# A change to a kernel

A Trainium2 kernel in Tile for eight cores. Each change is traced through the code before it is run; then its result is given, and at the end why.

## The inputs

From the reference program:

~~~python
D_MODEL = 1024
BATCH = 1
SEQ = 1024
DEPTH = 1
CTX_LEN = 256
GRID_W = 64
ATTN_HEADS = 4
ATTN_HEAD_DIM = 64
ATTN_V_DIM = 2 * ATTN_HEAD_DIM
ATTN_QK_W = ATTN_HEADS * 2 * ATTN_HEAD_DIM
ATTN_V_W = ATTN_HEADS * ATTN_V_DIM
CONV_W = 512
CONV_K = 3
MIX_W = ATTN_V_W + CONV_W
PROJ_W = 2 * ATTN_QK_W + ATTN_V_W + 3 * CONV_W
Q_BLOCK = 128
ROPE_BASE = 10000.0
ROT_AXIS = ATTN_HEAD_DIM // 2
N_EXPERTS = 16
CAP_FACTOR = 2
D_EXPERT = 1024
EPS = 1e-6
kernel_name = "hybrid_diffattn_shortconv_ecmoe_dit"
_drawn_inputs = setup_float32
def setup_float32(seed: int = 0) -> dict:
    key = jax.random.key(0)
    ks = jax.random.split(key, 24)
    f32 = jnp.float32
    nrm = lambda k, shape, s: jax.random.normal(k, shape, f32) * s
    gain = lambda k: 1.0 + 0.05 * jax.random.normal(k, (DEPTH, D_MODEL), f32)
    return {
        "x": nrm(ks[0], (BATCH, SEQ, D_MODEL), 1.0),
        "c": nrm(ks[1], (BATCH, D_MODEL), 1.0),
        "ctx": nrm(ks[2], (BATCH, CTX_LEN, D_MODEL), 1.0),
        "c_ctx": nrm(ks[3], (D_MODEL,), 1.0),
        "w_ada": nrm(ks[4], (DEPTH, D_MODEL, 6 * D_MODEL), 0.5 * D_MODEL ** -0.5),
        "b_ada": nrm(ks[5], (DEPTH, 6 * D_MODEL), 0.01),
        "norm_pre_mix": gain(ks[6]),
        "norm_post_mix": gain(ks[7]),
        "norm_pre_ffn": gain(ks[8]),
        "norm_post_ffn": gain(ks[9]),
        "w_in": nrm(ks[10], (DEPTH, D_MODEL, PROJ_W), D_MODEL ** -0.5),
        "conv_w": nrm(ks[11], (DEPTH, CONV_K, CONV_W), CONV_K ** -0.5),
        "lambda_q1": nrm(ks[12], (DEPTH, ATTN_HEAD_DIM), 0.1),
        "lambda_k1": nrm(ks[13], (DEPTH, ATTN_HEAD_DIM), 0.1),
        "lambda_q2": nrm(ks[14], (DEPTH, ATTN_HEAD_DIM), 0.1),
        "lambda_k2": nrm(ks[15], (DEPTH, ATTN_HEAD_DIM), 0.1),
        "subln_g": 1.0 + 0.05 * jax.random.normal(ks[16], (DEPTH, ATTN_V_DIM), f32),
        "w_out": nrm(ks[17], (DEPTH, MIX_W, D_MODEL), MIX_W ** -0.5),
        "w_router": nrm(ks[18], (DEPTH, D_MODEL, N_EXPERTS), D_MODEL ** -0.5),
        "w_gate": nrm(ks[19], (DEPTH, N_EXPERTS, D_MODEL, D_EXPERT), D_MODEL ** -0.5),
        "w_up": nrm(ks[20], (DEPTH, N_EXPERTS, D_MODEL, D_EXPERT), D_MODEL ** -0.5),
        "w_down": nrm(ks[21], (DEPTH, N_EXPERTS, D_EXPERT, D_MODEL), D_EXPERT ** -0.5),
    }
def setup_float32(seed=0):
    import zlib
    import numpy as np
    out = dict(_drawn_inputs(seed))
    spreads = {}
    factors = {'norm_post_ffn': 3.813,
     'lambda_q1': 2.726,
     'lambda_q2': 8.0,
     'lambda_k2': 3.059,
     'subln_g': 3.413}
    for name, (base, spread) in spreads.items():
        noise = np.random.default_rng([zlib.crc32(name.encode()), seed]).standard_normal(out[name].shape)
        drawn = base * np.exp(spread * noise) if base else spread * noise
        out[name] = __import__('jax').numpy.asarray(drawn.astype(out[name].dtype))
    for name, factor in factors.items():
        out[name] = (out[name] * factor).astype(out[name].dtype)
    return out
def setup_inputs():
    return {k: jnp.asarray(v).astype(jnp.bfloat16) for k, v in setup_float32(0).items()}
~~~

## The kernel

This version passes the check below. Parts that the changes do not touch are left out, as marked.

~~~python
import math
import numpy as np
from concourse.libnrt import PhysicalAddress
from concourse.replica_groups import get_dma_mask_from_physical, logical_to_physical_core_id
from concourse import mybir, bass
dt = mybir.dt
AX = mybir.AxisListType.X
ALU = mybir.AluOpType
AF = mybir.ActivationFunctionType
BF, FH, F32 = dt.bfloat16, dt.float16, dt.float32
M8 = ("core_a", "core_b", "hbm")
M4 = ("core_a", "core_b")
EPS = 1e-6
def input_shard_spec():
    return {
        "w_gate": (None, M8, None, None),
        "w_up": (None, M8, None, None),
        "w_down": (None, M8, None, None),
        "w_ada": (None, None, M8),
        "b_ada": (None, M8),
        "conv_w": (None, None, M4),
    }
def _consts():
    p = np.arange(128)
    ident = np.eye(128)
    R = np.zeros((128, 128))
# ... lines 27 to 33 left out
    iota = np.tile(np.arange(128) - 1000.0, (128, 1))
# ... lines 35 to 38 left out
    c16 = np.concatenate([ident, R, tri, ones, iota, mask, np.tile(np.array([0.0, 1.0, 1.0, 0.0]), (128, 1))], 1).astype(np.float16)
    rows = 16
    row = np.repeat(np.arange(rows), 64).astype(np.float64)
    col = np.tile(np.arange(64), rows).astype(np.float64)
# ... lines 43 to 48 left out
    E = np.zeros((48, 16, 128))
# ... lines 50 to 53 left out
def kernel(tc, ins, outs):
    nc = tc.nc
    out = outs[0]
    G = [list(range(8))]
    V, S, P, T, D = nc.vector, nc.scalar, nc.gpsimd, nc.tensor, nc.sync
# ... lines 59 to 62 left out
    def after(late, early):
        tc.add_manual_dep(late.ins, early.ins.name, mybir.DependencyInfo(mybir.DependencyClass.Sync, mybir.DependencyReason.DATA),
                          reason="issue order")
# ... lines 66 to 68 left out
    with tc.sbuf_pool(name="sb", bufs=1) as sb, tc.sbuf_pool(name="wk", bufs=2) as wk, \
            tc.psum_pool(name="pa", bufs=2) as pa, tc.psum_pool(name="pb", bufs=2) as pb, \
            tc.psum_pool(name="pc", bufs=2) as pc:
        def A(name):
            return pa.tile([128, 1024], F32, name=name, tag="a")
        def B(name):
            return pb.tile([128, 512], F32, name=name, tag="b")
        def C(name):
            return pc.tile([128, 512], F32, name=name, tag="c")
        vec = sb.tile([32, 128], BF, name="vec")
        V.memset(vec[:], 0.0)
        s2t = sb.tile([128, 8192], BF, name="s2t", tag="s2")
        wada = s2t[:, 0:6144].rearrange("p (k n) -> p k n", k=8)
        xcT = s2t[:, 6144:8192].rearrange("p (k n) -> p k n", k=8)
        c16 = sb.tile([128, 648], FH, name="c16")
        S.preload_act_table_set("silu_and_others")
        S.dma_start(out=vec[0:8, :], in_=ins["c"][0, :].rearrange("(k p) -> k p", p=128))
        S.dma_start(out=vec[8:16, :], in_=ins["c_ctx"][:].rearrange("(k p) -> k p", p=128))
        S.dma_start(out=vec[16:22, :], in_=ins["b_ada"][0, :].rearrange("(k p) -> k p", p=128))
        S.dma_start(out=vec[22:30, :], in_=ins["norm_pre_mix"][0, :].rearrange("(k p) -> k p", p=128))
        D.dma_start(out=c16[:, 0:128], in_=c16_d[:, 0:128])
# ... lines 90 to 92 left out
        xown = sb.tile([128, 1024], BF, name="xown")
        D.dma_start(out=xown[:], in_=ins["x"][0, bass.ds(pid * 128, 128), :])
        for k in range(4, 8, 2):
            D.dma_start(out=wada[:, k:k + 2], in_=wsrc[:, k:k + 2])
        vecb = sb.tile([32, 128], BF, name="vecb")
        P.memset(vecb[:], 0.0)
        def load_vecb():
            D.dma_start(out=vecb[0:8, :], in_=ins["norm_pre_ffn"][0, :].rearrange("(k p) -> k p", p=128))
            D.dma_start(out=vecb[8:9, :], in_=ins["subln_g"][:, :])
            D.dma_start(out=vecb[9:17, :], in_=ins["norm_post_mix"][0, :].rearrange("(k p) -> k p", p=128))
            D.dma_start(out=vecb[17:25, :], in_=ins["norm_post_ffn"][0, :].rearrange("(k p) -> k p", p=128))
            D.dma_start(out=vecb[25:28, :], in_=ins["conv_w"][0, :, :])
        lam4 = sb.tile([128, 4, 64], BF, name="lam4")
        xn = sb.tile([128, 10, 1024], BF, name="xn", tag="s1")
        wraw = sb.tile([128, 8, 6, 128], BF, name="wraw", tag="s3")
        wi = ins["w_in"][0].rearrange("(k p) (s n) -> p k s n", p=128, n=512)
        def load_x(i):
            return D.dma_start(out=xn[:, i:i + 2], in_=ins["x"][0, i * 128:(i + 2) * 128, :].rearrange("(i p) d -> p i d", p=128))
        def load_w(s):
            return D.dma_start(out=wraw[:, :, s, :], in_=wi[:, :, s, bass.ds(h * 128, 128)])
# ... lines 113 to 117 left out
        cs = sb.tile([128, 2, 1088], FH, name="cs", tag="cmp")
        D.dma_start(out=cs[:, :, 0:1024], in_=cs_d[:, :, :])
        load_w(0)
        D.dma_start(out=c16[:, 128:256], in_=c16_d[:, 128:256])
        D.dma_start(out=xn[:, 8:10], in_=ins["ctx"][0].rearrange("(i p) d -> p i d", p=128))
# ... lines 123 to 129 left out
        e48 = sb.tile([48, 256], FH, name="e48")
        D.dma_start(out=e48[:], in_=e48_d[:, bass.ds(pid * 256, 256)])
        wr = sb.tile([128, 8, 16], BF, name="wr")
        D.dma_start(out=wr[:], in_=ins["w_router"][0].rearrange("(k p) e -> p k e", p=128))
        wo = sb.tile([128, 8, 1024], BF, name="wo", tag="s7")
# ... lines 135 to 138 left out
        def load_experts(group, gate=None):
            for nm, e, k0, k1 in group:
                if (nm, e) not in wts:
                    lst, tag = {"w_gate": (wg, (None, "s3")), "w_up": (wu, (None, "s4")), "w_down": (wd, ("s2", "s5"))}[nm]
                    wts[nm, e] = sb.tile([128, 8, 1024], BF, name=f"{nm}{e}", tag=tag[e] or f"{nm}{e}")
# ... lines 144 to 153 left out
        ones_t = sb.tile([128, 128], FH, name="ones_t")
# ... lines 155 to 157 left out
        identb = sb.tile([128, 128], BF, name="identb")
        V.tensor_copy(identb[:], ident)
        epst = sb.tile([128, 1], F32, name="epst")
        V.memset(epst[:], EPS)
        onesb = sb.tile([128, 1], BF, name="onesb")
        P.memset(onesb[:], 1.0)
        def rms_rstd(dst, ms, w=1):
            m = sb.tile([128, w], F32, name=f"ms{nc_[0]}")
            nc_[0] += 1
            S.activation(m[:], ms, AF.Ln, bias=epst[:])
            return S.activation(dst, m[:], AF.Exp, scale=-0.5)
        nc_ = [0]
        def warm(n, rhs=None):
            pw = A("pw")
            for i in range(n):
                i_ = T.matmul(pw[:, 0:512], lhsT=identb[:], rhs=xn[:, 0, 0:512] if rhs is None else rhs, start=True, stop=True)
            return i_
# ... lines 175 to 177 left out
        csil = sb.tile([128, 2, 8], FH, name="csil")
# ... lines 179 to 183 left out
        cols = sb.tile([128, 64], F32, name="cols")
# ... lines 185 to 193 left out
        pay = sb.tile([128, 14], F32, name="pay")
        V.memset(pay[:, 13:14], 0.0)
        junk = sb.tile([128, 1024], BF, name="junk")
        S.activation(junk[:], xown[:], AF.Square, scale=1 / 32, accum_out=pay[:, 12:13])
        V.tensor_tensor(pay[:, 0:12].rearrange("p (j v) -> p j v", v=2), pm[:, 0:12].rearrange("p (j v) -> p j v", v=2),
                        cols[:, 16:22].unsqueeze(2).broadcast_to([128, 6, 2]), op=ALU.add)
        modr = sb.tile([128, 8, 14], F32, name="modr")
        with tc.collective(replica_groups=G, shared_outs=[modr[:]], sems=1) as cc:
            inc = cc.remote_dma_broadcast_einops(modr[:], pay[:], remote_sem=cc.sems[0], repeat="R p f -> S p R f")
            cc.wait_inc(cc.sems[0], inc, acquire=[modr[:]])
        xT = sb.tile([128, 8, 1092], BF, name="xT", tag="s4")
        P.memset(xT[:, :, 0:1], 0.0)
        P.memset(xT[:, :, 1025:1092], 0.0)
        xps = {}
        def xpose(i):
            pt = B(f"xt{i}") if i % 2 == 0 or i > 7 else C(f"xt{i}")
            xps[i] = pt[:].bitcast(BF).rearrange("p (k t) -> p k t", k=8)
            for k in range(8):
                T.transpose(xps[i][:, k, :], xn[:, i, k * 128:(k + 1) * 128], identb[:])
        def xevac(i):
            dst = xT[:, :, 1 + i * 128:1 + (i + 1) * 128] if i < 8 else xcT[:, :, (i - 8) * 128:(i - 7) * 128]
            if i % 2 == 0:
                V.tensor_copy(dst, xps[i])
            else:
                S.copy(dst, xps[i])
        s5t = sb.tile([128, 8192], FH, name="s5t", tag="s5")
        wp = s5t[:, 0:6144].rearrange("p (s k n) -> p s k n", k=8, s=6)
        wc = s5t[:, 6144:8192].rearrange("p (s k n) -> p s k n", k=8, s=2)
        wr2 = wraw[:].rearrange("p k s n -> p s k n")
        def scale_pool(dst, src, v, halves=2):
            for a_ in range(halves):
                n_ = dst.shape[1] // halves
                ks = slice(a_ * n_, (a_ + 1) * n_)
                i_ = P.tensor_tensor(dst[:, ks], src[:, ks], s1[:, ks, v:v + 1].broadcast_to([128, n_, 128]), op=ALU.mult)
                if pscale:
                    after(i_, pscale[-1])
                pscale.append(i_)
        def scale_w1(s, v=0, E=V):
            for k in range(8):
                dst = wp[:, s, k] if v == 0 else wc[:, s - 1, k]
                if E is S:
                    i_ = S.activation(dst, wr2[:, s, k], AF.Copy, scale=s1[:, k, v:v + 1])
                    if i_q:
                        after(i_, i_q[0])
# ... lines 238 to 244 left out
        bias = sb.tile([128, 12], F32, name="bias")
        def bias_cols(secs):
            pbias = B("pbias")
            for s in secs:
                for k in range(8):
                    T.matmul(pbias[:, 2 * s:2 * s + 2], lhsT=wr2[:, s, k], rhs=shv[:, k, :],
                             start=s == secs[0] and k == 0, stop=k == 7, skip_group_check=True)
            lo, hi = 2 * min(secs), 2 * max(secs) + 2
            def done():
                V.tensor_copy(bias[:, lo:hi], pbias[:, lo:hi])
            return done
        def view(t_, off, w):
            return t_[:, bass.ds(off, 1024)].rearrange("p (c t) -> p c t", t=128)[:, :, 0:w]
        P0 = par * 64
        mod = sb.tile([128, 8, 12], F32, name="mod")
        mv = mod[:].rearrange("p r (j v) -> p (r j) v", v=2)
        ss = sb.tile([128, 10], F32, name="ss")
        rstd = sb.tile([128, 10], F32, name="rstd")
        s1 = sb.tile([128, 8, 2], F32, name="s1v")
        shv = sb.tile([128, 8, 2], FH, name="shv")
        shb = sb.tile([128, 2, 128], FH, name="shb", tag="OT")
        drstd = sb.tile([128, 10, 128], FH, name="drstd", tag="ds2")
        rsb = sb.tile([128, 1348], FH, name="rsb", tag="hte0")
        csr = sb.tile([128, 2, 1088], FH, name="csr", tag="csr")
# ... lines 269 to 272 left out
        kT = [sb.tile([128, 1280], FH, name="kA", tag="kt"), sb.tile([128, 1280], FH, name="kB", tag="yb")]
        qT = [sb.tile([128, 512], FH, name="qA"), sb.tile([128, 512], FH, name="qB")]
        for m in range(2):
            P.memset(kT[m][64 - m * 64:128 - m * 64, :], -64.0)
        ab = sb.tile([128, 2, 1024], FH, name="ab", tag="t4y")
        abq = sb.tile([128, 2, 8, 64], FH, name="abq", tag="abq")
        btk = sb.tile([128, 2, 1024], FH, name="btk", tag="t4h")
        btq = sb.tile([128, 2, 8, 64], FH, name="btq", tag="sl0")
        def angles(hf):
            sl = slice(hf * 512, (hf + 1) * 512)
            for a_ in range(2):
                V.tensor_tensor(ab[:, a_, sl], pks[hf][:, 0:512], csr[:, a_, sl], op=ALU.mult)
        pks = []
        def proj_k(hf):
            pks.append(A("pk"))
            for k in range(8):
                T.matmul(pks[hf][:, 0:512], lhsT=wp[:, 1, k], rhs=xT[:, k, 1 + hf * 512:1 + (hf + 1) * 512],
                         start=k == 0, stop=k == 7)
        def rotate(dst, bt, ab_):
            pr = C("pr")
            for n_, (l_, r_) in enumerate(((ident, bt[0]), (Rm, bt[1]), (ident, ab_[0]), (Rm, ab_[1]))):
                T.matmul(pr[:], lhsT=l_, rhs=r_, start=n_ == 0, stop=n_ == 3)
            for m in range(2):
                i_ = S.copy(dst[m], pr[m * 64:m * 64 + 64, :])
            return i_
        ET = mybir.EngineType
        with tc.manual_schedule(engines={ET.PE, ET.Activation, ET.DVE}):
            xpose(0)
            xpose(1)
# ... lines 302 to 305 left out
            V.scalar_tensor_tensor(s1[:], mv[:, 8:16, :], 1.0, cols[:, 22:30].unsqueeze(2).broadcast_to([128, 8, 2]),
                                   op0=ALU.add, op1=ALU.mult)
            V.tensor_copy(shv[:], mv[:, 0:8, :])
            scale_w1(1)
# ... lines 310 to 319 left out
            for hf in range(2):
                T.matmul(px[:, hf * 512:(hf + 1) * 512], lhsT=ones,
                         rhs=drstd[:, hf * 4:(hf + 1) * 4].rearrange("p i t -> p (i t)"), start=True, stop=True)
            S.copy(rsb[:, 1:1025], px[:])
            xpose(5)
            xevac(4)
# ... lines 326 to 342 left out
            for i in range(2):
                S.activation(junk[:], xn[:, 8 + i], AF.Square, scale=1 / 32, accum_out=ss[:, 8 + i:9 + i])
            rms_rstd(rstd[:, 8:10], ss[:, 8:10], 2)
            scale_w1(1, 1, S)
# ... lines 347 to 372 left out
        sh2 = sb.tile([128, 8], F32, name="sh2v")
        P.tensor_copy(sh2[:], mv[:, 24:32, 0])
        PT = sb.tile([128, 2, 5, 1024], FH, name="PT", tag="s1")
        mxp = [sb.tile([128, 128], BF, name=f"mxp{qh}") for qh in range(2)]
        mx3 = [sb.tile([128, 4, 3], F32, name=f"mx3{qh}") for qh in range(2)]
        for t_ in mxp:
            P.memset(t_[:], 0.0)
        def rowmax(qh, pi, ql):
            n0, n1 = ((0, 512), (512, 1024), (1024, 1280))[pi]
            qt = qh * 2 + ql
            ps = A("ps1")
            for m in range(2):
                r0 = m * 64
                i_ = T.matmul(ps[:, m * 512:m * 512 + n1 - n0], lhsT=qT[m][r0:r0 + 64, qt * 128:(qt + 1) * 128], rhs=kT[m][r0:r0 + 64, n0:n1],
                         start=True, stop=True)
            V.reduce_max(mx3[qh][:, ql:4:2, pi], ps[:].rearrange("p (m x) -> p m x", m=2)[:, :, 0:n1 - n0], axis=AX)
            return i_
        def maxcols(qh):
            for m in range(2):
                V.reduce_max(mxp[qh][:, 64 - m * 64 + 2 * qh:64 - m * 64 + 2 * qh + 2], mx3[qh][:, 2 * m:2 * m + 2, :], axis=AX)
        def maxrows(qh):
            pmt = B("pmt")
            pmtb = pmt[:].bitcast(BF)[:, 0:128]
            T.transpose(pmtb, mxp[qh][:], identb[:])
            for m in range(2):
                hs = slice(64 - m * 64, 128 - m * 64)
                V.tensor_tensor(qT[m][hs, qh * 256:(qh + 1) * 256].rearrange("p (a b) -> p a b", a=2),
                                pmtb[hs, :].unsqueeze(1).broadcast_to([64, 2, 128]),
                                mask[hs, 2 * qh:2 * qh + 2].unsqueeze(2).broadcast_to([64, 2, 128]), op=ALU.mult)
        pos_, o1s, so, ro = {}, {}, {}, {}
        def scores(qh, kp):
            st = A("st")
            for k2 in range(2):
                kt = kp * 2 + k2
                for m in range(2):
                    T.matmul(st[:, m * 512 + k2 * 256:m * 512 + (k2 + 1) * 256], lhsT=kT[m][:, kt * 128:(kt + 1) * 128],
                             rhs=qT[m][:, qh * 256:(qh + 1) * 256], start=True, stop=True)
            S.activation(PT[:, qh, kp], st[:], AF.Exp, scale=0.125)
        def values(qh, kp):
            if kp == 0:
                pos_[qh] = [C("po"), C("po")]
            for k2 in range(2):
                kt = kp * 2 + k2
                for ql in range(2):
                    for m in range(2):
                        off = m * 512 + k2 * 256 + ql * 128
                        T.matmul(pos_[qh][ql][:, m * 256:m * 256 + 129], lhsT=PT[:, qh, kp, off:off + 128], rhs=vv[:, vidx[kt], 0:129],
                                 start=kt == 0 and m == 0, stop=kt == 9, skip_group_check=True)
        def combine_maps(qh):
            so[qh] = sb.tile([128, 2], F32, name=f"so{qh}")
            ro[qh] = sb.tile([128, 2], F32, name=f"ro{qh}")
            o1s[qh] = []
            rcs = [sb.tile([128, 2], F32, name=f"rc{qh}{ql}") for ql in range(2)]
            o0s = []
            for ql in range(2):
                p_ = pos_[qh][ql]
                V.reciprocal(rcs[ql][:], p_[:].rearrange("p (m f) -> p m f", m=2)[:, :, 128])
                o0 = wk.tile([128, 128], F32, name="o0", tag="o0")
                o0s.append(o0)
                if qh == 1:
                    S.activation(o0[:], p_[:, 0:128], AF.Copy, scale=rcs[ql][:, 0:1])
                else:
                    V.tensor_scalar(o0[:], p_[:, 0:128], rcs[ql][:, 0:1], None, op0=ALU.mult)
            for ql in range(2):
                V.tensor_scalar(rcs[ql][:, 1:2], rcs[ql][:, 1:2], nlam[:], None, op0=ALU.mult)
            for ql in range(2):
                o1 = sb.tile([128, 128], F32, name=f"o1{qh}{ql}", tag=f"o1t{ql}")
                V.scalar_tensor_tensor(o1[:], pos_[qh][ql][:, 256:384], rcs[ql][:, 1:2], o0s[ql][:], op0=ALU.mult, op1=ALU.add)
                o1s[qh].append(o1)
        def subln_a(qh):
            for ql in range(2):
                S.activation(junk[:, 0:128], o1s[qh][ql][:], AF.Square, scale=128 ** -0.5, accum_out=so[qh][:, ql:ql + 1])
            rms_rstd(ro[qh][:], so[qh][:], 2)
        def subln_b(qh):
            ons = []
            for ql in range(2):
                on = wk.tile([128, 128], FH, name="on", tag="on")
                V.tensor_scalar(on[:], o1s[qh][ql][:], ro[qh][:, ql:ql + 1], None, op0=ALU.mult)
                ons.append(on)
            pot = B("pot")
            poth = pot[:].bitcast(FH)[:, 0:256]
            for ql in range(2):
                tail_pe.append(T.transpose(poth[:, ql * 128:(ql + 1) * 128], ons[ql][:], ident))
            V.tensor_scalar(snd[:, 4 * qh:4 * qh + 4, 0, :], poth.rearrange("p (c t) -> p c t", t=64), sg[:], None, op0=ALU.mult)
        tail_pe = []
        bvb = sb.tile([128, 2, 128], FH, name="bvb", tag="wk2")
        vsrc = sb.tile([128, 5, 130], FH, name="vsrc", tag="snd")
        snd = sb.tile([128, 8, 2, 64], FH, name="snd", tag="snd")
        P.memset(vsrc[:, :, 128:130], 1.0)
        rown = sb.tile([128, 5], F32, name="rown")
        P.tensor_copy(rown[:, 0:4], rstd[:, bass.ds(par * 4, 4)])
        P.tensor_copy(rown[:, 4:5], rstd[:, bass.ds(par + 8, 1)])
        vall = sb.tile([128, 8, 650], FH, name="vall", tag="w_up0")
        vv = sb.tile([128, 10, 130], FH, name="vv", tag="sl1")
        vidx = [0, 1, 2, 3, 5, 6, 7, 8, 4, 9]
        def value_bias():
            pbv = C("pbv")
            T.matmul(pbv[:, 0:256], lhsT=ones, rhs=shb[:].rearrange("p a b -> p (a b)"), start=True, stop=True)
            S.copy(bvb[:].rearrange("p a b -> p (a b)"), pbv[:, 0:256])
        def value_rows(i):
            pvv = C("pvv")
            for k in range(8):
                if i < 4:
                    T.matmul(pvv[:, 0:128], lhsT=xT[:, k, bass.ds(par * 512 + 1 + i * 128, 128)], rhs=wp[:, 2, k], start=k == 0, stop=k == 7)
                else:
                    T.matmul(pvv[:, 0:128], lhsT=xcT[:, k, bass.ds(par * 128, 128)], rhs=wc[:, 1, k], start=k == 0, stop=k == 7)
            S.activation(vsrc[:, i, 0:128], pvv[:, 0:128], AF.Copy, scale=rown[:, i:i + 1])
            if i:
                i_add.append(add_bias(i))
        def add_bias(i):
            return P.tensor_tensor(vsrc[:, i, 0:128], vsrc[:, i, 0:128], bvb[:, 0 if i < 4 else 1], op=ALU.add)
        def value_exchange():
            with tc.collective(replica_groups=G, shared_outs=[vall[:]], sems=1) as cc:
                inc = cc.remote_dma_broadcast_einops(vall[:], vsrc[:].rearrange("p a b -> p (a b)"), remote_sem=cc.sems[0],
                                                     repeat="R p f -> S p R f")
                cc.wait_inc(cc.sems[0], inc, acquire=[vall[:]])
        gx = sb.tile([128, 4, 8, 66], FH, name="gx", tag="t4h")
        gcn, xcn, gbn, uu = gx[:, 0], gx[:, 1], gx[:, 2, :, 0:64], gx[:, 3]
        def conv_gx(s, dstt, hf):
            pg = B("pg")
            pg3 = pg[:, 0:264].rearrange("p (c t) -> p c t", t=66)
            dst = dstt[:, hf * 4:hf * 4 + 4]
            for k in range(8):
                T.matmul(pg3, lhsT=wp[:, s, k], rhs=view(xT[:, k], P0, 66)[:, hf * 4:hf * 4 + 4, :], start=k == 0, stop=k == 7)
            S.copy(dst, pg3)
            i_ = P.tensor_tensor(dst, dst, view(rsb, P0, 66)[:, hf * 4:hf * 4 + 4], op=ALU.mult)
            after(i_, i_pool[-1])
            i_pool.append(i_)
        def conv_gb(k0, k1):
            if k0 == 0:
                pgb_.append(B("pgb"))
            pgb3 = pgb_[0][:].rearrange("p (c t) -> p c t", t=64)
            for k in range(k0, k1):
                T.matmul(pgb3, lhsT=wp[:, 3, k], rhs=view(xT[:, k], P0 + 1, 64), start=k == 0, stop=k == 7, skip_group_check=True)
        pgb_ = []
        def conv_gbn():
            pgb3 = pgb_[0][:].rearrange("p (c t) -> p c t", t=64)
            V.tensor_tensor(gbn, pgb3, view(rsb, P0 + 1, 64), op=ALU.mult)
        yy = sb.tile([128, 2, 8, 64], F32, name="yy", tag="t4y")
        def conv_uu():
            V.tensor_scalar(xcn, xcn, bias[:, 10:11], None, op0=ALU.add)
            V.scalar_tensor_tensor(uu, gcn, bias[:, 8:9], xcn, op0=ALU.add, op1=ALU.mult)
            P.tensor_tensor(uu[:, 0, 0:1], uu[:, 0, 0:1], c16[:, bass.ds(644 + par * 2, 1)], op=ALU.mult)
            i_uu = P.tensor_tensor(uu[:, 7, 65:66], uu[:, 7, 65:66], c16[:, bass.ds(645 + par * 2, 1)], op=ALU.mult)
            i_pool.append(i_uu)
        def conv_taps():
            y0, y1 = yy[:, 0], yy[:, 1]
            V.tensor_scalar(y0, uu[:, :, 0:64], cols[:, 55:56], None, op0=ALU.mult)
            V.scalar_tensor_tensor(y1, uu[:, :, 1:65], cols[:, 56:57], y0, op0=ALU.mult, op1=ALU.add)
            V.scalar_tensor_tensor(y0, uu[:, :, 2:66], cols[:, 57:58], y1, op0=ALU.mult, op1=ALU.add)
        def conv_out():
            V.scalar_tensor_tensor(snd[:, :, 1, :], gbn, bias[:, 6:7], yy[:, 0], op0=ALU.add, op1=ALU.mult)
        gcol = sb.tile([128, 2, 8], F32, name="gcol")
        s2 = sb.tile([128, 8], F32, name="s2v")
        wrs = sb.tile([128, 8, 16], F32, name="wrs")
        wgs = sb.tile([128, 8, 16], F32, name="wgs", tag="wk1")
        pbe_ = sb.tile([128, 16], F32, name="pbe_")
        w3 = sb.tile([128, 2, 8, 3, 16], BF, name="w3", tag="hte1")
        be3 = sb.tile([128, 3, 16], BF, name="be3")
        W2all = sb.tile([128, 8, 48], BF, name="W2all")
        W2p = sb.tile([128, 48], BF, name="W2p")
        xw = sb.tile([128, 16], F32, name="xw")
        be = sb.tile([128, 16], F32, name="be")
        onesbb = sb.tile([128, 128], BF, name="onesbb")
        P.memset(onesbb[:], 1.0)
        def split3(E, dst, src, tag):
            r_ = sb.tile(list(src.shape), F32, name="r_", tag=tag)
            E.tensor_copy(dst[0], src)
            E.tensor_tensor(r_[:], src, dst[0], op=ALU.subtract)
            E.tensor_copy(dst[1], r_[:])
            return E.tensor_tensor(dst[2], r_[:], dst[1], op=ALU.subtract)
        def fold_t():
            pwt = B("pwt")
            pwtb = pwt[:].bitcast(BF).rearrange("p (k t) -> p k t", k=8)
            wsl = wo[:, bass.ds(pid, 1), :].rearrange("p a f -> p (a f)")
            for k in range(8):
                T.transpose(pwtb[:, k, :], wsl[:, k * 128:(k + 1) * 128], identb[:])
            V.tensor_copy(woT[:], pwtb)
        def fold_w():
            pw2 = B("pw2")
            for k in range(8):
                T.matmul(pw2[:, 0:48], lhsT=woT[:, k], rhs=w3[:, 0, k].rearrange("p s e -> p (s e)"), start=k == 0, stop=k == 7)
            w2 = sb.tile([128, 16], F32, name="w2")
            V.tensor_reduce(w2[:], pw2[:, 0:48].rearrange("p (s e) -> p e s", s=3), axis=AX, op=ALU.add)
            split3(V, [W2p[:, j * 16:(j + 1) * 16] for j in range(3)], w2[:], "w2r")
            with tc.collective(replica_groups=G, shared_outs=[W2all[:]], sems=1) as cc:
                inc = cc.remote_dma_broadcast_einops(W2all[:], W2p[:], remote_sem=cc.sems[0], repeat="R p f -> S p R f")
                cc.wait_inc(cc.sems[0], inc, acquire=[W2all[:]])
        def fold_x():
            pxw = B("pxw")
            for k in range(8):
                T.matmul(pxw[:, 0:48], lhsT=xT[:, k, bass.ds(pid * 128 + 1, 128)], rhs=w3[:, 1, k].rearrange("p s e -> p (s e)"),
                         start=k == 0, stop=k == 7)
            V.tensor_reduce(xw[:], pxw[:, 0:48].rearrange("p (s e) -> p e s", s=3), axis=AX, op=ALU.add)
        def fold_be():
            pbe = B("pbe")
            T.matmul(pbe[:, 0:48], lhsT=onesbb[:], rhs=be3[:].rearrange("p s e -> p (s e)"), start=True, stop=True)
            V.tensor_reduce(be[:], pbe[:, 0:48].rearrange("p (s e) -> p e s", s=3), axis=AX, op=ALU.add)
        def scale_act(s, k0, k1):
            for k in range(k0, k1):
                S.activation(wp[:, s, k], wr2[:, s, k], AF.Copy, scale=s1[:, k, 0:1])
        lam_init = 0.8 - 0.6 * math.exp(-0.3 * 0)
        dgs, i_gate, i_add, i_pool = [], [], [], []
        def make_dg(g):
            dg = sb.tile([128, 8, 128], FH, name="dg", tag=("ds1", "ds2")[g])
            dgs.append(dg)
            i_ = P.tensor_tensor(dg[:], ident.unsqueeze(1).broadcast_to([128, 8, 128]), gcol[:, g, :].unsqueeze(2).broadcast_to([128, 8, 128]),
                            op=ALU.mult)
            after(i_, i_pool[-1])
        with tc.manual_schedule(engines={ET.PE, ET.Activation, ET.DVE}):
# ... lines 583 to 589 left out
            T.matmul(pxc[:, 0:256], lhsT=ones, rhs=drstd[:, 8:10].rearrange("p i t -> p (i t)"), start=True, stop=True)
            S.copy(cols[:, 30:58], pvbb[:, 0:28])
            xevac(9)
            S.copy(rsb[:, 1092:1348], pxc[:, 0:256])
            value_rows(0)
            rowmax(0, 1, 0)
            V.scalar_tensor_tensor(s2[:], mv[:, 32:40, 0], 1.0, cols[:, 30:38], op0=ALU.add, op1=ALU.mult)
            pkc = C("pkc")
            for k in range(8):
                T.matmul(pkc[:, 0:256], lhsT=wc[:, 0, k], rhs=xcT[:, k, :], start=k == 0, stop=k == 7)
            kc_ = sb.tile([128, 256], FH, name="kc", tag="abq")
# ... lines 601 to 636 left out
            wbe = sb.tile([128, 8, 16], F32, name="wbe", tag="wk2")
# ... lines 638 to 641 left out
            maxcols(1)
            S.copy(vv[:, 0:5].rearrange("p b f -> p (b f)"), vall[:, bass.ds(h * 2, 1)].rearrange("p a f -> p (a f)"))
            maxrows(1)
            scores(0, 1)
            V.tensor_copy(vv[:, 5:10].rearrange("p b f -> p (b f)"), vall[:, bass.ds(h * 2 + 1, 1)].rearrange("p a f -> p (a f)"))
            bias_cols((3, 4, 5))()
            lp = sb.tile([128, 2, 64], F32, name="lp", tag="abq")
            V.tensor_tensor(lp[:], lam4[:, 0::2, :], lam4[:, 1::2, :], op=ALU.mult)
            ls = sb.tile([128, 2], F32, name="ls")
            V.reduce_sum(ls[:], lp[:], axis=AX)
            woT = sb.tile([128, 8, 128], BF, name="woT", tag="csr")
            fold_t()
            values(0, 0)
            scores(0, 2)
            le = sb.tile([128, 2], F32, name="le")
# ... lines 657 to 661 left out
            nlam = sb.tile([128, 1], F32, name="nlam")
            V.scalar_tensor_tensor(nlam[:], le[:, 1:2], -lam_init, le[:, 0:1], op0=ALU.add, op1=ALU.subtract)
            sg = sb.tile([128, 1], F32, name="sg")
            V.tensor_scalar(sg[:], cols[:, 38:39], 1.0 - lam_init, None, op0=ALU.mult)
            V.tensor_reduce(pbe_[:], wbe[:].rearrange("p k e -> p e k"), axis=AX, op=ALU.add)
            split3(V, [be3[:, j] for j in range(3)], pbe_[:], "ber")
            values(0, 2)
# ... lines 669 to 700 left out
        rec = sb.tile([128, 2, 8, 64], FH, name="rec", tag="sl0")
        with tc.collective(replica_groups=G, shared_outs=[rec[:]], sems=1) as cc:
            inc = cc.remote_dma_broadcast_einops(rec[:], snd[:], remote_sem=cc.sems[0], rearrange="R p S a f -> S p a R f")
            cc.wait_inc(cc.sems[0], inc, acquire=[rec[:]])
        G12 = sb.tile([128, 2, 1024], FH, name="G12")
        G1, G2 = G12[:, 0], G12[:, 1]
        for g in range(2):
            dg = dgs[g]
            pgx = A("pgx")
            for hf in range(2):
                i_ = T.matmul(pgx[:, hf * 512:(hf + 1) * 512], lhsT=ones, rhs=dg[:, hf * 4:(hf + 1) * 4].rearrange("p a b -> p (a b)"),
                              start=True, stop=True)
                after(i_, tail_pe[-1])
            S.copy(G12[:, g], pgx[:])
        warm(2, wo[:, 0, 0:512])
        pW = B("pW")
        pmx = [C("pmx"), C("pmx"), B("pmx")]
        sm2 = sb.tile([128, 3], F32, name="sm2")
        gm = sb.tile([128, 1024], F32, name="gm", tag="t4y")
        hh_ = sb.tile([128, 1024], F32, name="hh", tag="t4h")
        hb = sb.tile([128, 1024], BF, name="hb", tag="kt")
        hall = sb.tile([128, 8, 1024], BF, name="hall", tag="s1")
        ssh2 = sb.tile([128, 3], F32, name="ssh2")
        junk2 = sb.tile([128, 256], F32, name="junk2", tag="csr")
        pay2 = sb.tile([128, 84], F32, name="pay2")
        P.memset(pay2[:], 0.0)
        halves = [slice(0, 512), slice(512, 1024)]
        pieces = [slice(0, 512), slice(512, 768), slice(768, 1024)]
        for hf, sl in enumerate(pieces):
            n_ = sl.stop - sl.start
            for j in range(8):
                a_, hh = divmod(j, 4)
                lhs = rec[:, a_, 2 * hh:2 * hh + 2, :].rearrange("p r t -> p (r t)")
                i_ = T.matmul(pmx[hf][:, 0:n_], lhsT=lhs, rhs=wo[:, j, sl], start=j == 0, stop=j == 7)
                if hf == 0 and j == 0:
                    load_experts([("w_gate", 1, 2, 8), ("w_up", 1, 0, 2)], i_)
                if hf == 0:
                    T.matmul(pW[:, 0:48], lhsT=lhs, rhs=W2all[:, j], start=j == 0, stop=j == 7)
            S.activation(junk[:, 0:n_], pmx[hf][:, 0:n_], AF.Square, scale=1 / 32, accum_out=sm2[:, hf:hf + 1])
            if hf < 2:
                V.tensor_tensor(gm[:, sl], pmx[hf][:, 0:n_], G1[:, sl], op=ALU.mult)
        sm = sb.tile([128, 1], F32, name="sm")
        i_sm = V.reduce_sum(sm[:], sm2[:], axis=AX)
        rm = sb.tile([128, 1], F32, name="rm")
        rms_rstd(rm[:], sm[:])
        after(V.tensor_tensor(gm[:, 768:1024], pmx[2][:, 0:256], G1[:, 768:1024], op=ALU.mult), i_sm)
        mixw = sb.tile([128, 16], F32, name="mixw")
        V.tensor_reduce(mixw[:], pW[:, 0:48].rearrange("p (s e) -> p e s", s=3), axis=AX, op=ALU.add)
        for hf, sl in enumerate(pieces):
            if hf == 2:
                P.tensor_tensor(gm[:, sl], gm[:, sl], rm[:].broadcast_to([128, 256]), op=ALU.mult)
                P.tensor_tensor(hh_[:, sl], gm[:, sl], xown[:, sl], op=ALU.add)
            else:
                V.scalar_tensor_tensor(hh_[:, sl], gm[:, sl], rm[:], xown[:, sl], op0=ALU.mult, op1=ALU.add)
            if hf == 1:
                V.tensor_tensor_reduce(junk2[:], hh_[:, sl], hh_[:, sl], 1 / 1024, 0.0, ALU.mult, ALU.add, ssh2[:, 1:2])
            else:
                i_ = S.activation(junk[:, sl], hh_[:, sl], AF.Square, scale=1 / 32, accum_out=ssh2[:, hf:hf + 1])
                if hf == 2:
                    after(i_, i_sq)
                i_sq = i_
        def send_h(hf, gate=None):
            sl = halves[hf]
            i_ = P.tensor_copy(hb[:, sl], hh_[:, sl])
            if gate is not None:
                after(i_, gate)
            with tc.collective(replica_groups=G, shared_outs=[hall[:, :, sl]], sems=1) as cc:
                inc = cc.remote_dma_broadcast_einops(hall[:, :, sl], hb[:, sl], remote_sem=cc.sems[0], repeat="R p f -> S p R f")
                cc.wait_inc(cc.sems[0], inc, acquire=[hall[:, :, sl]])
        send_h(0)
        lt = sb.tile([128, 16], F32, name="lt")
        V.scalar_tensor_tensor(lt[:], mixw[:], rm[:], xw[:], op0=ALU.mult, op1=ALU.add)
        sh_ = sb.tile([128, 1], F32, name="ssh")
        V.reduce_sum(sh_[:], ssh2[:], axis=AX)
        rms_rstd(pay2[:, 16:17], sh_[:])
        lg = sb.tile([128, 16], F32, name="lg")
        i_lg = V.scalar_tensor_tensor(lg[:], lt[:], pay2[:, 16:17], be[:], op0=ALU.mult, op1=ALU.add)
        nm = sb.tile([128, 1], F32, name="nm")
        V.tensor_reduce(nm[:], lg[:], axis=AX, op=ALU.max, negate=True)
        ex = sb.tile([128, 16], F32, name="ex")
        es = sb.tile([128, 1], F32, name="es")
        i_ex = S.activation(ex[:], lg[:], AF.Exp, bias=nm[:], accum_out=es[:])
        after(S.preload_act_table_set("silu_and_others"), i_ex)
        V.reciprocal(es[:], es[:])
        b3 = sb.tile([128, 3, 16], BF, name="b3")
        r1 = sb.tile([128, 16], F32, name="r1")
# ... lines 787 to 792 left out
        def busy(n, gate=None):
            for _ in range(n):
                i_ = T.matmul(pwr[:, 0:512], lhsT=identb[:], rhs=xown[:, 0:512], start=True, stop=True)
                if gate is not None:
                    after(i_, gate)
# ... lines 798 to 803 left out
        affr = sb.tile([128, 8, 84], F32, name="affr", tag="snd")
        with tc.collective(replica_groups=G, shared_outs=[affr[:]], sems=1) as cc:
            inc = cc.remote_dma_broadcast_einops(affr[:], pay2[:], remote_sem=cc.sems[0], repeat="R p f -> S p R f")
            cc.wait_inc(cc.sems[0], inc, acquire=[affr[:]])
        send_h(1, i_pay)
        affT = sb.tile([48, 8, 128], BF, name="affT")
        i_aff = V.tensor_copy(affT[:], affr[0:48, :, 20:84].bitcast(BF))
        load_experts([("w_up", 1, 2, 8), ("w_down", 1, 0, 8)], i_aff)
        a2 = sb.tile([128, 2, 8], F32, name="a2")
        V.tensor_copy(a2[:], affr[:, :, bass.ds(pid * 2, 2)].rearrange("p r e -> p e r"))
        na2 = sb.tile([128, 2, 8], F32, name="na2")
        V.tensor_scalar(na2[:], a2[:], -1.0, None, op0=ALU.mult)
        rs2 = sb.tile([128, 8], F32, name="rs2")
        V.tensor_copy(rs2[:], affr[:, :, 16])
        zz = sb.tile([128, 8], F32, name="zz")
        V.memset(zz[:], 1.0)
        mo = sb.tile([128, 2, 2048], BF, name="mo", tag="s7")
        OHr = mo[:, 0].rearrange("p (e i s) -> p e i s", i=8, e=2)
        OHg = mo[:, 1].rearrange("p (e i s) -> p e i s", i=8, e=2)
        xs0 = sb.tile([128, 2, 4, 128], BF, name="xs0", tag="abq")
        xs1 = sb.tile([128, 2, 4, 128], BF, name="xs1", tag="csr")
        xsT = lambda e, k: (xs0 if k < 4 else xs1)[:, e, k % 4]
        OT = sb.tile([128, 2, 1024], BF, name="OT", tag="OT")
        yb = sb.tile([128, 2, 1024], BF, name="yb", tag="yb")
        NB = 5
        OTall, yall = [], []
        poss = []
        def rank(e):
# ... lines 832 to 839 left out
            cnt = sb.tile([128, 8], F32, name=f"cnt{e}")
            nb = NB if e == 0 else 0
            if e == 0:
                arow = sb.tile([128, NB * 128], F32, name="arow", tag="ds2")
                S.copy(arow[:], par_[:, 0:NB * 128])
            for i in range(nb, 8):
                i_ = S.activation(junk[:], par_[:], AF.Sign, bias=na2[:, e, i:i + 1], accum_out=cnt[:, i:i + 1])
                if e == 1 and i > 2:
                    after(i_, i_xs[-1])
            sel = sb.tile([128, 8], FH, name=f"sel{e}")
            if e == 0:
                prk = B("prk")
                for i in range(8):
                    cmp_ = wk.tile([128, NB * 128], BF, name="cmp_", tag="cmp_")
                    i_ = V.tensor_scalar(cmp_[:], arow[:], a2[:, e, i:i + 1], None, op0=ALU.is_lt)
                    for b_ in range(NB):
                        T.matmul(prk[:, b_:b_ + 1], lhsT=cmp_[:, b_ * 128:(b_ + 1) * 128], rhs=onesb[:],
                                 start=i == 0 and b_ == 0, stop=i == 7, skip_group_check=True)
                    busy(1, i_)
                V.tensor_scalar(sel[:, 0:nb], prk[:, 0:nb], 127.5, None, op0=ALU.is_lt)
            return lambda: slots(e, nb, sel, cnt)
        def slots(e, nb, sel, cnt):
            V.tensor_scalar(sel[:, nb:8], cnt[:, nb:8], -768.0, None, op0=ALU.is_lt)
            inc_ = sb.tile([128, 9], FH, name=f"incp{e}")
            P.memset(inc_[:], 0.0)
            V.tensor_tensor_scan(inc_[:, 1:9], zz[:], sel[:], 0.0, op0=ALU.mult, op1=ALU.add)
            ppos = B("ppos")
            T.matmul(ppos[:, 0:8], lhsT=tri, rhs=sel[:], start=True, stop=False)
            i_pp.append(T.matmul(ppos[:, 0:8], lhsT=ones, rhs=inc_[:, 0:8], start=False, stop=True))
            pos = sb.tile([128, 8], F32, name=f"pos{e}")
            V.scalar_tensor_tensor(pos[:], sel[:], -1000.0, ppos[:, 0:8], op0=ALU.mult, op1=ALU.add)
            poss.append(pos)
            for i in range(8):
                V.tensor_scalar(OHr[:, e, i], iota, pos[:, i:i + 1], rs2[:, i:i + 1], op0=ALU.is_equal, op1=ALU.mult)
        def gather(e):
            pxs = [C("pxs"), C("pxs")]
            for i, k in [(i, k0 + k) for k0 in (0, 4) for i in range(8) for k in range(4)]:
                    i_ = T.matmul(pxs[k // 4][:, (k % 4) * 128:(k % 4 + 1) * 128], lhsT=hall[:, i, k * 128:(k + 1) * 128], rhs=OHr[:, e, i],
                             start=i == 0 and k % 4 == 0, stop=i == 7, skip_group_check=True)
            i_gx.append(i_)
            for k in range(4):
                V.tensor_scalar(xs0[:, e, k], pxs[0][:, k * 128:(k + 1) * 128], s2[:, k:k + 1], sh2[:, k:k + 1], op0=ALU.mult, op1=ALU.add)
                i_ = S.activation(xs1[:, e, k], pxs[1][:, k * 128:(k + 1) * 128], AF.Identity, scale=s2[:, 4 + k:5 + k], bias=sh2[:, 4 + k:5 + k])
            i_xs.append(i_)
        i_xs, i_gx, i_pp = [], [], []
        def weigh(e):
            for i in range(8):
                V.tensor_scalar(OHg[:, e, i], iota, poss[e][:, i:i + 1], a2[:, e, i:i + 1], op0=ALU.is_equal, op1=ALU.mult)
        def share(e):
            po_ = B("poT")
            pob = po_[:].bitcast(BF)
            for i in range(8):
                T.transpose(pob[:, i * 128:(i + 1) * 128], OHg[:, e, i], identb[:])
            V.tensor_copy(OT[:, e], pob)
            o_ = sb.tile([128, 8, 1024], BF, name=f"OTall{e}", tag=("w_gate0", "s1")[e])
            OTall.append(o_)
            with tc.collective(replica_groups=G, shared_outs=[o_[:]], sems=1) as cc:
                inc = cc.remote_dma_broadcast_einops(o_[:], OT[:, e], remote_sem=cc.sems[0], repeat="R p f -> S p R f")
                cc.wait_inc(cc.sems[0], inc, acquire=[o_[:]])
        def ffn(e, mid=None):
            hTe = sb.tile([128, 8, 128], BF, name="hTe", tag=f"hte{e}")
            for fq in range(2):
                pgt = B("pgt")
                put = C("put")
                for kh in range(2):
                    for w_, p_ in ((wg, pgt), (wu, put)):
                        for f4 in range(4):
                            f = fq * 4 + f4
                            for k in range(kh * 4, kh * 4 + 4):
                                i_ = T.matmul(p_[:, f4 * 128:(f4 + 1) * 128], lhsT=w_[e][:, k, f * 128:(f + 1) * 128], rhs=xsT(e, k),
                                              start=f4 == 0 and k == 0, stop=k == 7, skip_group_check=True)
                                if fq == 0 and f4 == 0 and k == 0:
                                    after(i_, i_gx[e])
                sl_ = sb.tile([128, 512], F32, name="sl", tag=("sl0", "sl1")[fq])
                last_silu.append(S.activation(sl_[:], pgt[:], AF.Silu))
                V.tensor_tensor(hTe[:, fq * 4:(fq + 1) * 4].rearrange("p a b -> p (a b)"), sl_[:], put[:], op=ALU.mult)
            if mid is not None:
                mid()
            for hf in range(2):
                py = A("py")
                for f in range(8):
                    i_ = T.matmul(py[:, 0:512], lhsT=hTe[:, f], rhs=wd[e][:, f, hf * 512:(hf + 1) * 512],
                                  start=f == 0, stop=f == 7)
                if hf == 0:
                    V.tensor_copy(yb[:, e, 0:512], py[:, 0:512])
                else:
                    V.tensor_copy(yb[:, e, 512:768], py[:, 0:256])
                    V.tensor_copy(yb[:, e, 768:1024], py[:, 256:512])
            last_down.append(i_)
            y_ = sb.tile([128, 8, 128], BF, name=f"yall{e}", tag=("t4y", "snd")[e])
            yall.append(y_)
            with tc.collective(replica_groups=G, shared_outs=[y_[:]], sems=1) as cc:
                inc = cc.remote_dma_broadcast_einops(y_[:], yb[:, e].rearrange("p (s f) -> p s f", s=8), remote_sem=cc.sems[0],
                                                     rearrange="R p S f -> S p R f")
                cc.wait_inc(cc.sems[0], inc, acquire=[y_[:]])
        last_silu, last_down = [], []
        rank(0)()
        gather(0)
        slots1 = rank(1)
        weigh(0)
        ffn(0, lambda: (share(0), slots1()))
        weigh(1)
        share(1)
        gather(1)
        ffn(1)
        after(S.preload_act_table_set("natural_log_exp_and_others"), last_silu[-1])
        pf = [A("pf"), C("pf1"), C("pf2")]
        cuts = ((0, 4), (4, 7), (7, 8))
        fs = sb.tile([128, 8, 128], BF, name="fs", tag="kt")
        for e in range(2):
            for p_, (lo, hi) in zip(pf, cuts):
                for r in range(8):
                    for i in range(lo, hi):
                        i_ = T.matmul(p_[:, (i - lo) * 128:(i - lo + 1) * 128], lhsT=OTall[e][:, r, i * 128:(i + 1) * 128], rhs=yall[e][:, r],
                                      start=e == 0 and r == 0 and i == lo, stop=e == 1 and r == 7, skip_group_check=True)
                        if e == 0 and r == 0 and i == lo:
                            after(i_, last_down[-1])
                if e == 1:
                    S.copy(fs[:, lo:hi].rearrange("p a b -> p (a b)"), p_[:, 0:(hi - lo) * 128])
        ff = sb.tile([128, 1024], BF, name="ff", tag="ds1")
        with tc.collective(replica_groups=G, shared_outs=[ff[:]], sems=1) as cc:
            inc = cc.remote_dma_broadcast_einops(ff[:].rearrange("p (r f) -> p r f", r=8), fs[:], remote_sem=cc.sems[0],
                                                 rearrange="R p S f -> S p R f")
            cc.wait_inc(cc.sems[0], inc, acquire=[ff[:]])
        sf = sb.tile([128, 1], F32, name="sf")
        S.activation(junk[:], ff[:], AF.Square, scale=1 / 32, accum_out=sf[:])
        rf = sb.tile([128, 1], F32, name="rf")
        rms_rstd(rf[:], sf[:])
        ht2 = sb.tile([128, 1024], F32, name="ht2", tag="t4y")
        ob = sb.tile([128, 1024], BF, name="ob", tag="ds2")
        for sl in halves:
            V.tensor_tensor(ht2[:, sl], ff[:, sl], G2[:, sl], op=ALU.mult)
        for sl in [slice(q_ * 256, (q_ + 1) * 256) for q_ in range(4)]:
            V.scalar_tensor_tensor(ob[:, sl], ht2[:, sl], rf[:], hh_[:, sl], op0=ALU.mult, op1=ALU.add)
        D.dma_start(out=out[0, 0:128, :], in_=ob[:])
        oall = sb.tile([128, 7168], BF, name="oall", tag="s7")
        ocut = (0, 256, 512, 768, 1024)
        oal = [oall[:, 7 * a_:7 * b_].rearrange("p (r f) -> p r f", r=7) for a_, b_ in zip(ocut, ocut[1:])]
        for q_ in range(4):
            P.memset(oall[:, q_ * 1792:(q_ + 1) * 1792].bitcast(F32), 0.0)
        with tc.collective(replica_groups=G, shared_outs=[oall[:]], sems=4) as cc:
            for arm in tc.SwitchCoreId([mybir.EngineType.Pool]):
                rank_ = arm.logical % 8
                base = arm.logical - rank_
                phys = [logical_to_physical_core_id(base + r, arm.node_id_4, trn_type="TRN2") for r in range(8)]
                if rank_ == 0:
                    total = sum(bin(get_dma_mask_from_physical(phys[r], phys[0])).count("1") for r in range(1, 8))
                    cc.wait_entry_barrier(synchronizes=[oall[:]])
                    for hf in range(4):
                        cc.wait_inc(cc.sems[hf], total, acquire=[oal[hf]])
                else:
                    pa = PhysicalAddress.from_phys(phys[0], node_id=arm.node_id_4)
                    for hf in range(4):
                        cc.remote_dma(oal[hf][:, rank_ - 1], ob[:, ocut[hf]:ocut[hf + 1]], remote_sem=cc.sems[hf], pid=pa.pnc,
                                      routing_id=pa.rid, dma_engine_mask=get_dma_mask_from_physical(phys[rank_], phys[0]))
        for hf in range(4):
            sl = slice(ocut[hf], ocut[hf + 1])
            D.dma_start(out=out[0, 128:1024, sl].rearrange("(r p) f -> p r f", p=128), in_=oal[hf])
~~~

## The check

Each version is built for the chip and then run in the instruction-level simulator with its race detector on. The run must end, and the outputs must be finite and agree with the reference within bounds. A version can fail by a data race, a semaphore race, a deadlock, NaN or inf, wrong values, a read of memory that it has not written, or a refusal by the build. The simulator fills memory that was never written with NaN and refuses most reads of bytes that still belong to an earlier tile. Tile gives a tile its slot at its first write; tiles of one tag take their slots in the order in which the code first writes them, while other ready work may be reordered; a deadlock over slots is found when the kernel is built.

## Change 1, to the kernel above

~~~diff
--- before.py
+++ after.py
@@ -943,9 +943,9 @@
         gather(1)
         ffn(1)
         after(S.preload_act_table_set("natural_log_exp_and_others"), last_silu[-1])
-        pf = [A("pf"), C("pf1"), C("pf2")]
-        cuts = ((0, 4), (4, 7), (7, 8))
-        fs = sb.tile([128, 8, 128], BF, name="fs", tag="kt")
+        pf = [A("pf"), C("pf1"), C("pf2"), B("pf3")]
+        cuts = ((0, 4), (4, 6), (6, 7), (7, 8))
+        fs = sb.tile([128, 8, 130], BF, name="fs", tag="kt")
         for e in range(2):
             for p_, (lo, hi) in zip(pf, cuts):
                 for r in range(8):
@@ -955,23 +955,28 @@
                         if e == 0 and r == 0 and i == lo:
                             after(i_, last_down[-1])
                 if e == 1:
-                    S.copy(fs[:, lo:hi].rearrange("p a b -> p (a b)"), p_[:, 0:(hi - lo) * 128])
-        ff = sb.tile([128, 1024], BF, name="ff", tag="ds1")
+                    S.copy(fs[:, lo:hi, 0:128], p_[:, 0:(hi - lo) * 128].rearrange("p (a b) -> p a b", b=128))
+                    for i in range(lo, hi):
+                        V.tensor_tensor_reduce(junk2[:, 0:128], fs[:, i, 0:128], fs[:, i, 0:128], 1 / 1024, 0.0, ALU.mult, ALU.add,
+                                               fs[:, i, 128:130].bitcast(F32))
+        ff = sb.tile([128, 8, 130], BF, name="ff", tag="ds1")
         with tc.collective(replica_groups=G, shared_outs=[ff[:]], sems=1) as cc:
-            inc = cc.remote_dma_broadcast_einops(ff[:].rearrange("p (r f) -> p r f", r=8), fs[:], remote_sem=cc.sems[0],
+            inc = cc.remote_dma_broadcast_einops(ff[:], fs[:], remote_sem=cc.sems[0],
                                                  rearrange="R p S f -> S p R f")
             cc.wait_inc(cc.sems[0], inc, acquire=[ff[:]])
         sf = sb.tile([128, 1], F32, name="sf")
-        S.activation(junk[:], ff[:], AF.Square, scale=1 / 32, accum_out=sf[:])
+        V.reduce_sum(sf[:], ff[:, :, 128:130].bitcast(F32).rearrange("p r o -> p (r o)"), axis=AX)
         rf = sb.tile([128, 1], F32, name="rf")
         rms_rstd(rf[:], sf[:])
         ht2 = sb.tile([128, 1024], F32, name="ht2", tag="t4y")
         ob = sb.tile([128, 1024], BF, name="ob", tag="ds2")
-        for sl in halves:
-            V.tensor_tensor(ht2[:, sl], ff[:, sl], G2[:, sl], op=ALU.mult)
+        for E, sl in zip((V, P), halves):
+            E.tensor_tensor(ht2[:, sl].rearrange("p (r f) -> p r f", f=128), ff[:, sl.start // 128:sl.stop // 128, 0:128],
+                            G2[:, sl].rearrange("p (r f) -> p r f", f=128), op=ALU.mult)
         for sl in [slice(q_ * 256, (q_ + 1) * 256) for q_ in range(4)]:
             V.scalar_tensor_tensor(ob[:, sl], ht2[:, sl], rf[:], hh_[:, sl], op0=ALU.mult, op1=ALU.add)
-        D.dma_start(out=out[0, 0:128, :], in_=ob[:])
+        for sl in halves:
+            D.dma_start(out=out[0, 0:128, sl], in_=ob[:, sl])
         oall = sb.tile([128, 7168], BF, name="oall", tag="s7")
         ocut = (0, 256, 512, 768, 1024)
         oal = [oall[:, 7 * a_:7 * b_].rearrange("p (r f) -> p r f", r=7) for a_, b_ in zip(ocut, ocut[1:])]
~~~

### Trace

**Step 1. The diff, hunk by hunk.**
- `pf` gains a fourth PSUM tile, `B("pf3")` (tag `b`). `cuts` becomes four ranges.
- `fs` grows from `[128, 8, 128]` to `[128, 8, 130]` BF, tag `kt`.
- The evacuating `S.copy` writes `fs[:, lo:hi, 0:128]`. Eight new `V.tensor_tensor_reduce` calls write `junk2[:, 0:128]` and put a float32 sum in `fs[:, i, 128:130].bitcast(F32)`.
- - `ff` becomes `[128, 8, 130]` BF, tag `ds1`, and the collective takes it without a rearranged view.
- `sf` comes from `V.reduce_sum` over eight float32 words of `ff` instead of an `S.activation`.
- The `ht2` products are split over `V` and `P`. The store of `ob` is split in two.

**Step 2. PSUM tiles and cuts.** Tag `a` has two slots of 4 KiB (two banks each), and tags `b` and `c` have two slots of one bank each: 4 + 2 + 2 = 8 banks. `pf` takes one `a`, two `c` and one `b`.

The new ranges are (0,4), (4,6), (6,7) and (7,8), with 512, 256, 128 and 128 float32 columns, so each group stays in one bank. The index `(i - lo) * 128` runs 0..384, 0..128, 0 and 0.

Does any group clear another's bits? `start=e == 0 and r == 0 and i == lo` fires once per tile, and each tile has its own bank. In the (4,6) bank, i=5 at r=0 finds its bits clear and overwrites, which the Trainium skill's PSUM page describes for a later group with disjoint columns. The last trip, e=1 and r=7, ends every group.

Can `pf3` get a slot? Earlier `b` tiles in the printed code, such as `poT` and `pgt`, are read by `V.tensor_copy(OT[:, e], pob)` or by the Silu. None of those readers needs `pf3`, so that slot comes free.

**Step 3. The fs payload.** Row i starts at byte 260·i, and its sum at 260·i + 256: 256 for i=0, 1296 for i=4, 2076 for i=7. All are multiples of 4, so the float32 view is aligned, and two BF elements make one F32, giving `[128, 1]`. The copy fills columns 0:128 and the accumulator fills 128:130, so all 130 columns are written before the send.

The size is 8·130·2 = 2080 bytes. Tag `kt` already holds `kA`, 1280·2 = 2560 bytes, so `kt` does not grow. Tag `ds1` held 2048 bytes in the printed tiles and may grow by 32, which is small.

The sum itself is float32: 1/1024 times the squares, added over 128 columns. Eight such parts make the mean square over 1024 columns, the same quantity that `AF.Square, scale=1 / 32` accumulated.

**Step 4. The scratch operand of the new reduce.** The full output goes to `junk2[:, 0:128]`. Who owns `junk2`'s bytes by then? Its allocation is:

`junk2 = sb.tile([128, 256], F32, name="junk2", tag="csr")`

The pool is `tc.sbuf_pool(name="sb", bufs=1)`, so tag `csr` has exactly one slot. Its printed users, in the order of first writes, are `csr`, `woT` (written in `fold_t`), `junk2`, and then:

`xs1 = sb.tile([128, 2, 4, 128], BF, name="xs1", tag="csr")`

`junk2` gets its slot at its first write, the reduce of `hh_[:, sl]` at `hf == 1` into `ssh2[:, 1:2]`. `xs1` is first written in `gather(0)`, by `S.activation(xs1[:, e, k], pxs[1][...], AF.Identity, ...)` with e=0 and k=0.

In the version before the change, that one reduce is the only printed accessor of `junk2`. The slot is released after it, and `xs1` takes it over.

**Step 5. When the slot is released after the change.** A tile's release depends on all of its accessors. `junk2` now has nine: the old reduce and the eight in the tail, for i = 0..3, 4..5, 6 and 7. There is no new `sb.tile` call for `junk2` in the tail, so the same tile is named and no fresh slot request is made for it. The release therefore cannot come before the i=7 reduce has run.

With one slot, the first write of `xs1` waits for that release.

**Step 6. Does the tail reduce need xs1?** Followed backwards from the first new reduce, i=0:
- It reads `fs[:, 0, 0:128]`, written by `S.copy(fs[:, lo:hi, 0:128], p_...)` at e=1.
- That copy reads `pf[0]`, accumulated by matmuls with `rhs=yall[e][:, r]`.
- `yall[0]` is received from `yb[:, 0]`, which is copied from `py`, the product of `hTe` and `wd[0]`.
- `hTe` comes from `pgt` and `put`, whose matmuls use `rhs=xsT(e, k)`. For k = 4..7 this is `xs1[:, e, k % 4]`.
- Those columns are written by the `gather(0)` activations.

So `xs1`'s first write waits for the release of `junk2`. The release waits for the tail reduces, and these need data computed from `xs1`. The cycle closes on data dependences, and no reordering of ready work removes an edge from it.

Could another slot of the tag break it? `bufs=1` rules that out. Could the tail write instead land in `xs1`'s bytes as a race? The tail calls name `junk2`, whose slot is still held, so `xs1` never receives those bytes. Explicit `after` edges play no part in the cycle.

**Step 7. The remaining hunks.** The collective's pattern `R p S f -> S p R f` now takes `fs` as `[p, S, f]` and `ff` as `[p, R, f]` with f=130 on both sides. `cc.wait_inc(cc.sems[0], inc, acquire=[ff[:]])` still covers the whole of `ff`.

`V.reduce_sum` reads eight float32 words with a step of 260 bytes, all received, and writes `sf`, which `rms_rstd` reads.

For the split product, `halves` gives row ranges 0:4 and 4:8, with shapes `[128, 4, 128]` for `ht2`, `ff` and `G2`. The second half runs on GpSimd with all three operands in SBUF. The rule that GpSimd has no PSUM access is therefore not touched. The `ob` reads at q_=2 and q_=3 take `ht2` columns written by `P`, a cross-engine dependence on tracked tiles, for which Tile emits the wait.

The two stores cover columns 0:512 and 512:1024 of rows 0:128, disjoint and together complete.

**Step 8. Weighing.** The payload layout, PSUM groups, sums and split products hold up. The omitted parts of `rank` and the expert loads do not bear on the cycle, since its allocation, writes and reads are all printed.

The one fault is the reuse of `junk2` after `xs1` is due to take its only slot. It is certain on every schedule, and since slots are assigned at build time it should be met before any value is computed. The forecast is a deadlock over the `csr` slot, found by the build.

Verdict before the run: it deadlocks (chance of passing: 3 in 100).

### Result

The version deadlocked.

~~~text
concourse.bass_interp.DeadlockException: Deadlock detected!
Tile oall_2095 (needed by I-2096, InstMemset from kernel.py::984) is waiting for a slot of tag 's7' of pool 'sb' (bufs=1); all of that tag's slots are held by mo_1273.
Tile OTall0_1618 (needed by I-1619, InstRemoteDMABroadcastHostgenTriggerAnt from kernel.py::896) is waiting for a slot of tag 'w_gate0' of pool 'sb' (bufs=1); all of that tag's slots are held by w_gate0_1099.
Tile xs1_1275 (needed by I-1441, InstActivation from kernel.py::882) is waiting for a slot of tag 'csr' of pool 'sb' (bufs=1); all of that tag's slots are held by junk2_1143.
Tile put_1540 (needed by I-1557, InstMatmult from kernel.py::909) is waiting for a slot of tag 'c' of pool 'pc' (bufs=2); all of that tag's slots are held by put_1471, pxs_1375.
Tile poT_1608 (needed by I-1609, InstMatmult from kernel.py::892) is waiting for a slot of tag 'b' of pool 'pb' (bufs=2); all of that tag's slots are held by pgt_1470, pgt_1539.
If the tiles on a line above must be live at the same time, raise bufs= for their tag or give some of them another tag.
Core 0, ins I-1443, InstActivation from kernel.py::882 deadlocked waiting for instruction I-1441, InstActivation from kernel.py::882 to start in instruction I-1443
Core 0, ins I-1445, InstActivation from kernel.py::882 deadlocked waiting for instruction I-1441, InstActivation from kernel.py::882 to start in instruction I-1445
Core 0, ins I-1455, InstActivation from kernel.py::846 deadlocked waiting for instruction I-1447, InstActivation from kernel.py::882 to complete in instruction I-1455
Core 0, ins I-1456, InstActivation from kernel.py::846 deadlocked waiting for instruction I-1447, InstActivation from kernel.py::882 to complete in instruction I-1456
Core 0, ins I-1456, InstActivation from kernel.py::846 deadlocked waiting for instruction I-1455, InstActivation from kernel.py::846 to complete in instruction I-1456
Core 0, ins I-1457, InstActivation from kernel.py::846 deadlocked
~~~

## Trying a fix

Steps 4 to 6 found it: xs1_1275, needed by I-1441 (line 882), waits for the one csr slot held by junk2_1143. The other slot lines and the waits on I-1441 follow. The tail scratch needs its own tile, first written after xs1.

~~~diff
--- before.py
+++ after.py
@@ -947,4 +947,5 @@
         cuts = ((0, 4), (4, 6), (6, 7), (7, 8))
         fs = sb.tile([128, 8, 130], BF, name="fs", tag="kt")
+        jf = sb.tile([128, 128], F32, name="jf", tag="csr")
         for e in range(2):
             for p_, (lo, hi) in zip(pf, cuts):
@@ -958,5 +959,5 @@
                     S.copy(fs[:, lo:hi, 0:128], p_[:, 0:(hi - lo) * 128].rearrange("p (a b) -> p a b", b=128))
                     for i in range(lo, hi):
-                        V.tensor_tensor_reduce(junk2[:, 0:128], fs[:, i, 0:128], fs[:, i, 0:128], 1 / 1024, 0.0, ALU.mult, ALU.add,
+                        V.tensor_tensor_reduce(jf[:], fs[:, i, 0:128], fs[:, i, 0:128], 1 / 1024, 0.0, ALU.mult, ALU.add,
                                                fs[:, i, 128:130].bitcast(F32))
         ff = sb.tile([128, 8, 130], BF, name="ff", tag="ds1")
~~~

With the patch junk2 ends at its old reduce, so xs1 can take csr. The new jf is written only after ffn(1) has read xs1 and its results have come back, so it waits for nothing that needs it. It takes 512 bytes inside a slot sized for larger tiles. What remains is a fault that the deadlock hid, in the 130-column send, the strided sum or the split product; each looks sound in the printed code. Chance of passing: 88 in 100.

The patched version produced NaN or inf.

~~~text
concourse.bass_interp.WorkerFailure: Worker process crashed during simulation: 1 (exit code 1), 4 (exit code 1), 5 (exit code 1)
Worker 1 raised bass_rust.NonfiniteError: fs_1933 has 1 nan elements, 0.006009615384615385%
(The other workers' errors are in this exception's `raised`, and on stderr.)
~~~

### A second try, on top of the first

The first cause held: the slot deadlock is gone, and a fault it hid now shows. The message names fs_1933: 1 NaN, 0.006009615 percent, which is one of 16640 = 128·130 elements, one destination row of the send. The columns 128:130 hold a float32 sum, but fs is a BF tile and fs[:] sends them as two BF elements. The sum's low 16 bits are mantissa bits; read alone as BF they make a NaN when the exponent bits are all ones. The fs and ff lines with 130 BF columns set this off. The payload can travel as float32 words: there the sum is itself, and a pair of BF values takes its exponent from a finite upper half. Float32 tiles with BF views supply this at both ends, as pay2 and affr do.

~~~diff
--- before.py
+++ after.py
@@ -946,5 +946,6 @@
         pf = [A("pf"), C("pf1"), C("pf2"), B("pf3")]
         cuts = ((0, 4), (4, 6), (6, 7), (7, 8))
-        fs = sb.tile([128, 8, 130], BF, name="fs", tag="kt")
+        fp = sb.tile([128, 8, 65], F32, name="fs", tag="kt")
+        fs = fp[:].bitcast(BF)
         jf = sb.tile([128, 128], F32, name="jf", tag="csr")
         for e in range(2):
@@ -960,12 +961,13 @@
                     for i in range(lo, hi):
                         V.tensor_tensor_reduce(jf[:], fs[:, i, 0:128], fs[:, i, 0:128], 1 / 1024, 0.0, ALU.mult, ALU.add,
-                                               fs[:, i, 128:130].bitcast(F32))
-        ff = sb.tile([128, 8, 130], BF, name="ff", tag="ds1")
-        with tc.collective(replica_groups=G, shared_outs=[ff[:]], sems=1) as cc:
-            inc = cc.remote_dma_broadcast_einops(ff[:], fs[:], remote_sem=cc.sems[0],
+                                               fp[:, i, 64:65])
+        fg = sb.tile([128, 8, 65], F32, name="ff", tag="ds1")
+        ff = fg[:].bitcast(BF)
+        with tc.collective(replica_groups=G, shared_outs=[fg[:]], sems=1) as cc:
+            inc = cc.remote_dma_broadcast_einops(fg[:], fp[:], remote_sem=cc.sems[0],
                                                  rearrange="R p S f -> S p R f")
-            cc.wait_inc(cc.sems[0], inc, acquire=[ff[:]])
+            cc.wait_inc(cc.sems[0], inc, acquire=[fg[:]])
         sf = sb.tile([128, 1], F32, name="sf")
-        V.reduce_sum(sf[:], ff[:, :, 128:130].bitcast(F32).rearrange("p r o -> p (r o)"), axis=AX)
+        V.reduce_sum(sf[:], fg[:, :, 64], axis=AX)
         rf = sb.tile([128, 1], F32, name="rf")
         rms_rstd(rf[:], sf[:])
~~~

The bytes and their places stay the same: 65 float32 words are the old 260 bytes per row, and word 64 is the old columns 128:130. The send now reads only finite float32 words, and the later reads use BF columns 0:128 or word 64 alone. The new risk is slicing a BF view of a three-dimensional float32 tile, of which affr shows a close example. The stages after the send have not yet been shown to run. Chance of passing: 88 in 100.

The patched version passed the check.

The pass confirms that both causes are gone. `jf` cures the slot cycle in the program itself and gives up nothing of the change. The float32 tiles send the same bytes, so that half answers only the simulator's reading of them as BF. Where the second try says "when the exponent bits are all ones", the fraction must also be nonzero, or the value is inf. That `pay2` carries BF rests on left-out lines. The patched version was not run on a chip.

## Why change 1 failed

The rule is Tile's: a tile's release depends on all its accessors, and the tiles of one tag share its `bufs` slots. Before the change, the reduce into `ssh2[:, 1:2]` was the only printed use of `junk2`, so its slot came free before `gather(0)`.

The second rule is the simulator's: a value is judged finite in the dtype through which it is read. Before the change, `fs` held BF values alone, so sending it as BF read no half of a float32. The sum was sound as float32, and a copy moves its bytes unaltered.

On a chip. The build stops while the instructions are being ordered, so no program exists and nothing reaches a chip.

The trace in hindsight. The forecast was right, and for the reported cause. Steps 4 to 6 decided it: one `csr` slot, `junk2` kept alive by the tail reduces, and the path from `xs1` through `xsT(e, k)` back to `fs`.

Step 8 went too far in saying that the payload layout holds up and that there is one fault. Step 3 checked the alignment and size of the sum, and step 7 the shapes of the send, but neither asked in which dtype the send reads the sum. Once the cycle was gone, that reading stopped the first try. The bitcast accumulator itself ran in that try, and the result shows no objection to it; the patched version writes the sum through a float32 tile.

The first build stopped before any value existed, so it said nothing of the values in steps 2, 3 and 7. The patched version keeps the four `pf` tiles, the split product and the two stores, and passed with them together.

To carry over. When a change reuses an old scratch tile later in a Tile kernel, list the tiles that take its tag's slots in between, and check whether the new use must wait, by data or by order, for anything that uses one of them. When it packs a wider value into a narrow tile, check also the dtype in which every later reader, a send included, reads those bytes.
